# A change to a kernel

A Trainium2 kernel in raw Bass. Each change is traced through the code before it is run; then its result is given, and at the end why.

## The inputs

From the reference program:

~~~python
D_MODEL = 1024
BATCH = 1
SEQ = 1024
DEPTH = 1
HEAD_DIM = 64
N_ATT_HEADS = 6
N_KV_GROUPS = 2
ATT_WIDTH = N_ATT_HEADS * HEAD_DIM
KV_WIDTH = N_KV_GROUPS * HEAD_DIM
N_IDX_HEADS = 8
IDX_DIM = 32
TOPK_MAX = 256
Q_BLOCK = 128
CONV_CHANNELS = 384
SHORT_CONV_K = 3
N_CROSS_HEADS = 4
CROSS_WIDTH = N_CROSS_HEADS * HEAD_DIM
MEM_LEN = 256
N_BRANCHES = 3
D_FF = 2816
FFN_CONV_K = 3
ROPE_THETA = 500000.0
ROPE_FRACTION = 4
NORM_EPS = 1e-6
PROJ_SIZES = (ATT_WIDTH, KV_WIDTH, KV_WIDTH, N_IDX_HEADS * IDX_DIM, IDX_DIM, N_IDX_HEADS,
              3 * CONV_CHANNELS, CROSS_WIDTH, N_BRANCHES * D_MODEL)
PROJ_WIDTH = sum(PROJ_SIZES)
N_MIXERS = 2
N_MEM = 256
MEM_HEADS = 4
MEM_HD = 64
SB_HEADS = 12
SB_HD = 64
SB_BLOCK = 128
HG_HEADS = 6
HG_DK = 128
HG_DV = 128
HG_CHUNK = 64
D_FF_2 = 4 * D_MODEL
D_MIX = SB_HEADS * SB_HD + MEM_HEADS * MEM_HD
SB_PROJ = 3 * SB_HEADS * SB_HD + MEM_HEADS * MEM_HD
N_LAYERS_A = (DEPTH + N_MIXERS - 1) // N_MIXERS
LN_EPS = 1e-5
def setup_inputs(seed=0):
    out = dict(first_inputs(seed))
    for name, value in second_inputs(seed + 1).items():
        if name != "x":
            out[name + "_2"] = value
    return out
def setup_inputs(seed=0):
    import zlib
    import numpy as np
    out = dict(_drawn_inputs(seed))
    spreads = {}
    factors = {'b_gate': 8.0, 'g_mem': 8.0, 'g_ffn': 4.074, 'g_final': 2.702, 'ln_ffn_b_2': 2.782}
    for name, (base, spread) in spreads.items():
        noise = np.random.default_rng([zlib.crc32(name.encode()), seed]).standard_normal(out[name].shape)
        drawn = base * np.exp(spread * noise) if base else spread * noise
        out[name] = __import__('jax').numpy.asarray(drawn.astype(out[name].dtype))
    for name, factor in factors.items():
        out[name] = (out[name] * factor).astype(out[name].dtype)
    return out
~~~

## The kernel

This version passes the check below. Parts that the changes do not touch are left out, as marked.

~~~python
from contextlib import ExitStack
import numpy as np
import concourse.bass as bass
from concourse import mybir
F32 = mybir.dt.float32
F32R = mybir.dt.float32r
ACT = mybir.ActivationFunctionType
ALU = mybir.AluOpType
AX = mybir.AxisListType
P = 128
S = 1024
D = 1024
KB = D // P
TB = S // P
MEM = 256
HD = 64
ATT_H, GROUPS = 6, 2
IDX_H, IDX_D = 8, 32
TOPK = 256
CONV = 384
FF, FF2 = 2816, 4096
SB_H = 12
FB, FB2 = FF // P, FF2 // P
FG = 4
EPS_RMS, EPS_LN = 1e-6, 1e-5
ALPHA = 2.0 ** 0.25
SCALE = HD ** -0.5
IDX_SCALE = (IDX_H * IDX_D) ** -0.5
NEG = -1e30
TAKEN = -3e38
BIG_E = 2.0 ** 60
RAW = 2
T_KI = 0
T_QI = 1
T_K = 3
T_Q = 4
T_V = 7
T_MEM = 8
T_CONV = 14
T_GATE = 23
T_ATT = T_GATE + 4 * KB
T_WO = T_ATT + KB // 2
T_FF = T_WO + KB
FULL, REST = FB // FG, FB % FG
FF_TILES = 2 * FG + KB // 2
T_REST = T_FF + FULL * FF_TILES
T_MEM2 = T_REST + 2 * REST + KB // 2
T_SB = T_MEM2 + 6
T_OUT2 = T_SB + 3 * SB_H // 2
# ... lines 50 to 52 left out
TILES = T_FF2 + FF2_GROUPS * FF2_TILES
FF_USES = 2 * FG + KB
U_REST = T_FF + FULL * FF_USES
U_MEM2 = U_REST + 2 * REST + KB
U_SB = U_MEM2 + 6
# ... lines 58 to 66 left out
SMALL_N = _at
ROUNDS = TOPK // 8
IDX_STEPS = (TB - TOPK // P) * IDX_H
DSA_STEPS = TB * ATT_H
MATRICES = ("ident", "ones", "swap_att", "swap_idx", "rep_ki", "rep_swap_ki", "causal_q", "strict_add", "neg_later",
            "neg_earlier")
def stick_plan():
    return [(hh, th, a, max(0, a * P - 512 * th)) for th in range(2) for a in range(4 * th + 3, -1, -1)
            for hh in range(2)]
PLAN = stick_plan()
NS = len(PLAN)
BODY = 2 * NS
CARRIES = np.cumsum([PLAN[n % NS][2] > 0 for n in range(BODY)]).tolist()
BETWEEN = {0: (0, 0, 2), 1: (0, 2, 4), **{n: (0, n + 2, n + 3) for n in range(2, 6)},
           9: (1, 0, 2), 10: (1, 2, 4), 11: (1, 4, 6), 12: (1, 6, 7), 13: (1, 7, 8),
           15: (2, 0, 2), **{n: (2, n - 14, n - 13) for n in range(16, 22)}}
SUM_LAG, PV_LAG = 3, 5
COPY_V, TURN_V, SPLIT_V, COPY_K, COPY_Q = 6, 7, 8, 14, 22
def score_at(i):
    return P * (i * (i + 1) // 2)
def repeat(eng, n, body):
    body(0)
    with eng.Fori(1, n) as i:
        body(i)
def build(nc, io, out):
    with ExitStack() as ctx:
        base = (nc.sbuf_base + 31) // 32 * 32
        def at(name, shape, dtype, kib):
            return nc.alloc_sbuf_tensor_at(name, shape, dtype, offset=base + int(kib * 1024))
        def sem(name):
            return ctx.enter_context(nc.semaphore(name))
        def pair(name):
            return [sem(f"{name}{s}") for s in range(2)]
        raw = at("raw", [P, RAW, D], F32, 0)
        w_hi = at("w_hi", [P, 2, D], F32R, 8)
        w_lo = at("w_lo", [P, 2, D], F32R, 16)
        a_hi = at("a_hi", [P, KB, S], F32R, 24)
        a_lo = at("a_lo", [P, KB, S], F32R, 56)
        T = at("T", [P, 4, S], F32, 88)
# ... lines 106 to 110 left out
        zero = at("zero", [P, 8], F32, 111.75)
        Y0 = 112
# ... lines 113 to 142 left out
        sq_hi, sq_lo, sk_hi, sk_lo = (at(n, [P, 2, S], F32R, Y0 + 8 * m) for m, n in enumerate(("sq_hi", "sq_lo", "sk_hi",
                                                                                               "sk_lo")))
        sv_t = at("sv_t", [P, S], F32, Y0 + 32)
        stick_mats = at("stick_mats", [P, 4, P], F32R, Y0 + 36)
        ident_r, strict_r, later_r, earlier_r = (stick_mats[:, n, :] for n in range(4))
        sv_hi, sv_lo = (at(n, [P, 2, TB, P], F32R, Y0 + 70 + 8 * m) for m, n in enumerate(("sv_hi", "sv_lo")))
        stick_hi, stick_lo = (at(n, [P, 2, 512], F32R, Y0 + 86 + 4 * m) for m, n in enumerate(("stick_hi", "stick_lo")))
        sp_hi, sp_lo = (at(n, [P, 4, 512], F32R, Y0 + 94 + 8 * m) for m, n in enumerate(("sp_hi", "sp_lo")))
        def par(name, k=0):
            return small[:, SMALL[name] + k:SMALL[name] + k + 1]
        row_max, neg_max = tiny[:, 0:8], tiny[:, 8:16]
        row_sum, inv_sum = tiny[:, 16:24], tiny[:, 24:32]
        std, rstd = tiny[:, 32:40], tiny[:, 40:48]
        best = tiny[:, 48:96].rearrange("p (b e) -> p b e", e=8)
        taps_act, taps_dve = tiny[:, 96:96 + 6 * FG], tiny[:, 128:128 + 6 * FG]
        wi_f = tiny[:, 160:160 + TB * IDX_H].rearrange("p (i h) -> p i h", h=IDX_H)
        dense = ctx.enter_context(nc.psum_tensor("dense", [P, 2, S], F32))
        side = ctx.enter_context(nc.psum_tensor("side", [P, 2, S], F32))
        weights_loaded = [sem(f"weights_loaded{r}") for r in range(RAW)]
        weights_rounded, weights_split = sem("weights_rounded"), sem("weights_split")
        tile_done, first_done = sem("tile_done"), sem("first_of_two_done")
# ... lines 164 to 192 left out
        sp_round, sp_split = sem("softplus_rounded"), sem("softplus_split")
        later_ready, carried, arg_ready = sem("later_sums_ready"), sem("carried"), sem("exponent_ready")
        w_ready, w_round, w_split = sem("stick_weights_ready"), sem("stick_weights_rounded"), sem("stick_weights_split")
        pv_done, y_copied = sem("stick_pv_done"), sem("stick_heads_copied")
        x_spilled, x_returned = sem("x_spilled"), [sem(f"x_returned{n}") for n in range(2)]
        spill_gate = nc.dram_tensor("spill_gate", [KB, P, S], F32).ap()
        spill_x = nc.dram_tensor("spill_x", [P, KB, S], F32).ap()
        spill_part = nc.dram_tensor("spill_part", [KB, P, S], F32).ap()
        block = ctx.enter_context(nc.Block())
        def out_bank(hh, c0=0):
            return dense[:, 1, 512 * hh + c0:512 * hh + 512]
        def sum_bank(hh, c0=0):
            return side[:, 0, 512 * hh + c0:512 * hh + 512]
        def z_bank(n, c0=0):
            return side[:, 1, 512 * (n % 2) + c0:512 * (n % 2) + 512]
        def strip(t, n, c0):
            return t[:, (n % 4) // 2, (n % 2) * 512 + c0:(n % 2) * 512 + 512]
        def group_end(n):
            hh, th, a, _ = PLAN[n % NS]
            return 2 * (n // NS) + th if hh == 1 and a == 0 else None
        def emptied(eng, u, i=0, per=0):
            eng.wait_ge(sums_free[u % 2], i * (per // 2) + (u // 2 + 1))
        def meet(eng, me, count):
            count[0] += 1
            eng.drain().then_inc(met[me], 1)
            for other in met:
                if other != me:
                    eng.wait_ge(met[other], count[0])
        @block.sync
        def _(sp):
            sp.dma_start(x_in[:, :, :], io["x_t"]).then_inc(x_loaded, 16)
            sp.dma_start(small[:, :], io["small"]).then_inc(consts_in, 16)
            for r in range(RAW):
                sp.dma_start(raw[:, r, :], io["w_stream"][r]).then_inc(weights_loaded[r], 16)
            for name in MATRICES:
                sp.dma_start(mats[name][:, :], io[name]).then_inc(consts_in, 16)
            sp.dma_start(m_in[:, :, :], io["mem_t"]).then_inc(mem_loaded, 16)
            sp.dma_start(rope_tab[:, :, :], io["rope_tab"]).then_inc(consts_in, 16)
            with sp.Fori(1, TILES // RAW) as i:
                for r in range(RAW):
                    sp.wait_ge(weights_split, i * RAW + (r - RAW + 1))
                    sp.dma_start(raw[:, r, :], io["w_stream"][bass.ds(i * RAW + r, 1)].rearrange("a p k -> p (a k)")
                                 ).then_inc(weights_loaded[r], 16)
            for r in range(TILES % RAW):
                t = TILES // RAW * RAW + r
                sp.wait_ge(weights_split, t - RAW + 1)
                sp.dma_start(raw[:, r, :], io["w_stream"][t]).then_inc(weights_loaded[r], 16)
        CONSTS = 16 * (len(MATRICES) + 2)
        @block.gpsimd
        def _(pool):
            def split(t, r, loads):
                pool.wait_ge(weights_loaded[r], loads)
                pool.tensor_tensor(w_hi[:, r % 2, :], raw[:, r, :], zero[:, 0:1].broadcast_to([P, D]), ALU.add).then_inc(weights_rounded, 1)
                pool.wait_ge(weights_rounded, t + 1)
                pool.tensor_tensor(w_lo[:, r % 2, :], raw[:, r, :], w_hi[:, r % 2, :].bitcast(F32), ALU.subtract
                                   ).then_inc(weights_split, 1)
            pool.memset(zero[:, :], 0.0)
            pool.drain()
            for r in range(RAW):
                if r >= 2:
                    pool.wait_ge(tile_done, r - 1)
                split(r, r, 16)
            with pool.Fori(1, TILES // RAW) as i:
                for r in range(RAW):
                    pool.wait_ge(tile_done, i * RAW + (r - 1))
                    split(i * RAW + r, r, i * 16 + 16)
            for r in range(TILES % RAW):
                t = TILES // RAW * RAW + r
                pool.wait_ge(tile_done, t - 1)
                split(t, r, 16 * (TILES // RAW) + 16)
        @block.tensor
        def _(pe):
            met_n, norm_n = [0], {"sq": 0, "mean": 0, "diag": 0}
            def halves(psum, s, width=S):
                return [psum[:, s, c:min(c + 512, width)] for c in range(0, width, 512)]
            def product(slot, outs, hi, lo, blocks, at_block=0, ready=None, begin=0, end=True):
                for b in range(begin, blocks):
                    w = slice(P * (at_block + b), P * (at_block + b) + P)
# ... lines 271 to 280 left out
                return last
            def tile(t, u, hi=a_hi, lo=a_lo, blocks=KB, width=S, at_block=0, ready=None, i=0, per=(0, 0),
                     done=tile_done):
                s = u % 2
                if u >= 2:
                    pe.wait_ge(sums_free[s], i * (per[1] // 2) + u // 2)
                pe.wait_ge(weights_split, i * per[0] + (t + 1))
                product(t % 2, halves(dense, s, width), hi, lo, blocks, at_block, ready).then_inc(done, 1)
            def means(src, blocks, sem_ready):
                for k in range(KB):
                    pe.wait_ge(sem_ready, norm_n["sq"] + k + 1)
                    for b in range(blocks):
                        last = pe.matmul(side[:, 0, b:b + 1], src(k)[:, b * P:b * P + P], par("inv_d"),
                                         start=k == 0 and b == 0, stop=k == KB - 1, skip_group_check=True)
                    last.then_inc(squares_used if k < KB - 1 else mean_ready, 1)
            def spread(blocks):
                pe.wait_ge(diag_ready, norm_n["diag"] + 1)
                norm_n["diag"] += 1
                for b in range(blocks):
                    last = pe.matmul(side[:, 1, b * P:b * P + P], ones[:, :], T[:, 2, b * P:b * P + P], start=True,
                                     stop=True, skip_group_check=True)
                last.then_inc(spread_ready, 1)
            def rms(blocks):
                means(lambda k: T[:, k % 2, :], blocks, squares)
                norm_n["sq"] += KB
                spread(blocks)
            def layer_norm():
                pe.wait_ge(centred, norm_n["mean"] + 1)
                norm_n["mean"] += 1
                for k in range(KB):
                    for b in range(TB):
                        last = pe.matmul(side[:, 0, b:b + 1], x_res[:, k, b * P:b * P + P], par("inv_d"),
                                         start=k == 0 and b == 0, stop=k == KB - 1, skip_group_check=True)
                last.then_inc(mean_ready, 1)
                spread(TB)
                rms(TB)
# ... lines 317 to 320 left out
            def turn(n, src, matrices):
                for m, (v, matrix) in enumerate(matrices):
                    if m == 0:
                        emptied(pe, n)
                    if v >= 2:
                        pe.wait_ge(turn_free[v % 2], v // 2)
                    for c in range(0, S, 512):
                        last = pe.matmul(side[:, v % 2, c:c + 512], matrix[:, :], src[:, c:c + 512], start=True, stop=True)
                    last.then_inc(turned, 1)
# ... lines 330 to 358 left out
            def probs_turn(n, n0, blocks):
                pe.wait_ge(lg_p, n0 + n + 1)
                if n >= 2:
                    pe.wait_ge(lg_oc, n0 + n - 1)
                for b in range(blocks):
                    last = pe.transpose(dense[:, n % 2, b * P:b * P + P], T[:, n % 2, b * P:b * P + P], ident[:, :])
                last.then_inc(lg_t, 1)
# ... lines 366 to 406 left out
            def gate_blocks(i):
                for j in range(2):
                    for c in range(4):
                        t = T_GATE + 4 * j + c
                        if c < 3:
                            tile(t, t, i=i, per=(8, 8))
                        else:
                            tile(t, t, hi=yc_hi, lo=yc_lo, blocks=3, i=i, per=(8, 8), done=first_done)
                            if not isinstance(i, int):
                                pe.wait_ge(branch_free[j], i)
                            product(t % 2, halves(side, j), ym_hi, ym_lo, 2, at_block=3).then_inc(tile_done, 1)
# ... lines 418 to 451 left out
            def feed(t0, u0, ups, hidden, blocks, per, ready, n0):
                def group(i):
# ... lines 454 to 465 left out
                    for m in range(2):
                        product(t % 2, halves(dense, (u0 + ups + m) % 2), b_hi, b_lo, blocks, m * blocks, begin=blocks - 1
                                ).then_inc(tile_done if m else first_done, 1)
                    for c in range(1, KB // 2):
                        for m in range(2):
# ... lines 471 to 480 left out
            memory(T_MEM2, U_MEM2, m_hi, m_lo, parts["mem2"][1], qc2_f, TB + DSA_STEPS, 1)
            def project(i, p, c, begin, end, sums=dense[:, 0, :]):
                t = T_SB + 3 * p + c
                if begin == 0:
# ... lines 485 to 488 left out
                    if c == 2 and p:
                        pe.wait_ge(qk_split, i * 4 + (2 * p + 1))
                    pe.wait_ge(weights_split, i * 6 + (t + 1))
                last = product(t % 2, [sums[:, 0:512], sums[:, 512:S]], a_hi, a_lo, end, begin=begin, end=end == KB)
                if end == KB:
                    last.then_inc(tile_done, 1)
            def turn_values(i, p, sums=dense[:, 0, :]):
                pe.wait_ge(v_copied, i * 2 + (p + 1))
                for b in range(TB):
                    last = pe.transpose(sums[:, b * P:b * P + P], sv_t[:, b * P:b * P + P], ident[:, :])
                last.then_inc(v_turned, 1)
            def stick_pairs(i, end=False):
                for n in range(BODY + PV_LAG):
                    if n < BODY:
                        pr, (hh, th, a, c0) = n // NS, PLAN[n % NS]
                        r = slice(HD * hh, HD * hh + HD)
                        kb, tk = slice(a * P, a * P + P), slice(512 * th + c0, 512 * th + 512)
                        if n % NS == 0:
                            pe.wait_ge(qk_split, i * 4 + (2 * pr + 2))
                        if n >= 2:
                            pe.wait_ge(z_copied, i * BODY + (n - 1))
                        z = z_bank(n, c0)
                        if a >= 4 * th:
                            pe.matmul(z[:, 0:P], ident_r, strict_r, start=True, stop=False, skip_group_check=True)
                        pe.matmul(z, sk_hi[r, pr, kb], sq_hi[r, pr, tk], start=a < 4 * th, stop=False, skip_group_check=True)
                        pe.matmul(z, sk_hi[r, pr, kb], sq_lo[r, pr, tk], start=False, stop=False, skip_group_check=True)
                        pe.matmul(z, sk_lo[r, pr, kb], sq_hi[r, pr, tk], start=False, stop=True, skip_group_check=True
                                  ).then_inc(z_ready, 1)
                    if SUM_LAG < n <= BODY + SUM_LAG and PLAN[(n - SUM_LAG - 1) % NS][2] > 0:
                        m = n - SUM_LAG - 1
                        hh, th, a, c0 = PLAN[m % NS]
                        pe.wait_ge(arg_ready, i * BODY + (m + 1))
                        pe.matmul(sum_bank(hh, c0), earlier_r, sp_hi[:, m % 4, c0:512], start=False, stop=False,
                                  skip_group_check=True)
                        pe.matmul(sum_bank(hh, c0), earlier_r, sp_lo[:, m % 4, c0:512], start=False, stop=True,
                                  skip_group_check=True).then_inc(carried, 1)
                    if SUM_LAG <= n < BODY + SUM_LAG:
                        m = n - SUM_LAG
                        hh, th, a, c0 = PLAN[m % NS]
                        pe.wait_ge(sp_split, i * BODY + (m + 1))
                        pe.matmul(sum_bank(hh, c0), later_r, sp_hi[:, m % 4, c0:512], start=a == 4 * th + 3, stop=False,
                                  skip_group_check=True)
                        pe.matmul(sum_bank(hh, c0), later_r, sp_lo[:, m % 4, c0:512], start=False, stop=True,
                                  skip_group_check=True).then_inc(later_ready, 1)
                    if n >= PV_LAG:
                        m = n - PV_LAG
                        pr, (hh, th, a, c0) = m // NS, PLAN[m % NS]
                        first = a == 4 * th + 3
                        if first and m >= 2:
                            pe.wait_ge(y_copied, i * 8 + 2 * (2 * pr + th))
                        pe.wait_ge(w_split, i * BODY + (m + 1))
                        w_hi_m, w_lo_m = stick_hi[:, m % 2, c0:512], stick_lo[:, m % 2, c0:512]
                        o = out_bank(hh, c0)
                        pe.matmul(o, sv_hi[:, pr, a, :], w_hi_m, start=first, stop=False, skip_group_check=True)
                        pe.matmul(o, sv_hi[:, pr, a, :], w_lo_m, start=False, stop=False, skip_group_check=True)
                        pe.matmul(o, sv_lo[:, pr, a, :], w_hi_m, start=False, stop=a == 0, skip_group_check=True
                                  ).then_inc(pv_done, 1)
                    if n < BODY and not (end and n >= NS):
                        if n % NS in BETWEEN:
                            project(i, n // NS + 1, *BETWEEN[n % NS])
                        elif n % NS == TURN_V:
                            turn_values(i, n // NS + 1)
                pe.wait_ge(y_copied, i * 8 + 8)
# ... lines 552 to 570 left out
        def _(act):
            met_n, norm_n = [0], {"sq": 0, "used": 0, "mean": 0, "scaled": 0}
            def rms_squares(src, width):
                for k in range(KB):
                    if k >= 2:
                        act.wait_ge(squares_used, norm_n["used"] + k - 1)
                    act.activation(T[:, k % 2, 0:width], src(k), ACT.Square).then_inc(squares, 1)
                norm_n["used"] += KB - 1
                norm_n["mean"] += 1
            def root(blocks, eps):
                act.wait_ge(mean_ready, norm_n["mean"])
                act.activation(std[:, 0:blocks], side[:, 0, 0:blocks], ACT.Sqrt, bias=eps).then_inc(std_ready, 1)
            def round_scaled(dst, src, which, shift=None):
                for k in range(KB):
                    act.wait_ge(scaled, norm_n["scaled"] + k + 1)
                    if shift is not None:
                        act.activation(x_res[:, k, :], src(k), ACT.Identity, bias=par(shift, k)).then_inc(shifted, 1)
                        act.drain()
                        if dst is not None:
                            act.activation(dst[:, k, :], x_res[:, k, :], ACT.Copy).then_inc(parts[which][0], 1)
                    else:
                        act.activation(dst[:, k, :], src(k), ACT.Copy).then_inc(parts[which][0], 1)
                norm_n["scaled"] += KB
            act.wait_ge(consts_in, CONSTS)
# ... lines 595 to 647 left out
            def copy_turned(n, n0, width):
                act.wait_ge(lg_t, n0 + n + 1)
                if n >= 2:
                    act.wait_ge(lg_o, n0 + n - 1)
                act.activation(T[:, 2 + n % 2, 0:width], dense[:, n % 2, 0:width], ACT.Copy).then_inc(lg_tc, 1)
# ... lines 653 to 708 left out
            def fetch(j):
                act.dma_start(back[:, 2 * (j % 2), :], spill_gate[j]).then_inc(fetched[j % 2], 16)
                act.dma_start(back[:, 2 * (j % 2) + 1, :], spill_part[j]).then_inc(fetched[j % 2], 16)
# ... lines 712 to 714 left out
            for k in range(3):
                act.activation(ya_hi[:, k, :], ya_f[:, k, :], ACT.Copy).then_inc(parts["ya"][0], 1)
            for j in range(KB):
                act.wait_ge(merged_sum, j + 1)
                act.activation(a_hi[:, j, :], T[:, j % 2, :], ACT.Copy).then_inc(parts["merged"][0], 1)
                if j + 2 < KB:
                    fetch(j + 2)
# ... lines 722 to 725 left out
            act.wait_ge(mem2_loaded, 16)
            act.activation(m_hi[:, :, :], m_in[:, :, :], ACT.Copy).then_inc(parts["mem2"][0], 1)
            def gated(i, t0, n_f, f0, per):
                cols = SMALL["taps_ff"] + 6 * f0
# ... lines 730 to 733 left out
                for f in range(n_f):
                    for c in range(2):
                        t = t0 + 2 * f + c
                        u = gu[0] + 2 * f + c
                        act.wait_ge(tile_done, i * per + (t + 1))
                        slot = 2 * (f % 2) + c
                        if f >= 2 or not isinstance(i, int) or f0:
# ... lines 741 to 745 left out
                    act.wait_ge(product_ready, i * FG + (f0 + f + 1))
                    act.activation(b_hi[:, f, :], T[:, 2 * (f % 2), :], ACT.Copy).then_inc(parts["hidden"][0], 1)
            gu = [T_FF]
            repeat(act, FULL, lambda i: gated(i, T_FF, FG, 0, FF_TILES))
# ... lines 750 to 760 left out
            def take(i, p, c, sums=dense[:, 0, :]):
                act.wait_ge(tile_done, i * 6 + (T_SB + 3 * p + c + 1))
                if c == 0:
                    act.activation(sv_t[:, :], sums, ACT.Copy).then_inc(v_copied, 1)
                elif c == 1:
                    act.activation(sk_hi[:, p % 2, :], sums, ACT.Copy).then_inc(qk_rounded, 1)
                else:
                    act.activation(sq_hi[:, p % 2, :], sums, ACT.Copy, scale=SCALE).then_inc(qk_rounded, 1)
            def stick_pairs(i, end=False):
                def sp_strip(n):
                    return strip(T[:, 0:2, :], n, PLAN[n % NS][3])
                def z_strip(n):
                    return strip(T[:, 2:4, :], n, PLAN[n % NS][3])
                for n in range(BODY + SUM_LAG + 1):
                    if n > SUM_LAG:
                        w = n - SUM_LAG - 1
                        if w >= 2:
                            act.wait_ge(pv_done, i * BODY + (w - 1))
                        act.wait_ge(w_ready, i * BODY + (w + 1))
                        act.activation(stick_hi[:, w % 2, PLAN[w % NS][3]:512], z_strip(w), ACT.Copy).then_inc(w_round, 1)
                    if 2 <= n < BODY + 2:
                        m = n - 2
                        if m >= 4:
                            if PLAN[(m - 4) % NS][2] > 0:
                                act.wait_ge(carried, i * CARRIES[-1] + CARRIES[m - 4])
                            else:
                                act.wait_ge(later_ready, i * BODY + (m - 3))
                        act.wait_ge(sp_ready, i * BODY + (m + 1))
                        act.activation(sp_hi[:, m % 4, PLAN[m % NS][3]:512], sp_strip(m), ACT.Copy).then_inc(sp_round, 1)
                    if n < BODY:
                        act.wait_ge(z_ready, i * BODY + (n + 1))
                        act.activation(sp_strip(n), z_bank(n, PLAN[n % NS][3]), ACT.Exp).then_inc(e_ready, 1)
                    if 1 <= n <= BODY:
                        m = n - 1
                        act.wait_ge(e_clip, i * BODY + (m + 1))
                        act.activation(sp_strip(m), sp_strip(m), ACT.Ln, bias=1.0).then_inc(ln_ready, 1)
                    if n < BODY:
                        if n >= 4:
                            act.wait_ge(w_split, i * BODY + (n - 3))
                        act.activation(z_strip(n), z_bank(n, PLAN[n % NS][3]), ACT.Copy).then_inc(z_copied, 1)
                    if SUM_LAG <= n < BODY + SUM_LAG:
                        m = n - SUM_LAG
                        act.wait_ge(arg_ready, i * BODY + (m + 1))
                        act.activation(z_strip(m), z_strip(m), ACT.Exp).then_inc(w_ready, 1)
                    if n < BODY and not (end and n >= NS) and n % NS in (COPY_V, COPY_K, COPY_Q):
                        take(i, n // NS + 1, (COPY_V, COPY_K, COPY_Q).index(n % NS))
            for c in range(3):
# ... lines 808 to 815 left out
            for k in range(KB):
                act.activation(a_hi[:, k, :], y2_f[:, k, :], ACT.Copy).then_inc(parts["y2"][0], 1)
            meet(act, "act", met_n)
            def layer_norm(dst, which, shift):
# ... lines 820 to 833 left out
            def squared_relu(i):
                for f in range(FG):
                    act.wait_ge(squared, i * FG + (f + 1))
                    act.activation(b_hi[:, f, :], T[:, f, :], ACT.Copy).then_inc(parts["hidden2"][0], 1)
            repeat(act, FF2_GROUPS, squared_relu)
            meet(act, "act", met_n)
# ... lines 840 to 845 left out
        def _(dve):
            met_n, norm_n = [0], {"mean": 0, "std": 0, "spread": 0, "parts": 0, "shift": 0}
            def diagonals(values, blocks):
                for b in range(blocks):
                    last = dve.tensor_scalar(T[:, 2, b * P:b * P + P], ident[:, :], values[:, b:b + 1], None, ALU.mult)
                last.then_inc(diag_ready, 1)
                norm_n["spread"] += 1
                dve.wait_ge(spread_ready, norm_n["spread"])
            def inverse_std(blocks):
                norm_n["std"] += 1
                dve.wait_ge(std_ready, norm_n["std"])
                dve.reciprocal(rstd[:, 0:blocks], std[:, 0:blocks])
                dve.drain()
                diagonals(rstd, blocks)
            def low(dst, k, src, which, n):
                dve.wait_ge(parts[which][0], n)
                dve.tensor_tensor(dst[1], src, dst[0].bitcast(F32), ALU.subtract).then_inc(parts[which][1], 1)
            def scale_all(src, dst, gain, which, hi, lo, width, ring=0, lag=1):
                for k in range(KB + lag):
                    if k < KB:
                        if ring and k >= ring:
                            dve.wait_ge(parts[which][1], k - ring + 1)
                        dve.scalar_tensor_tensor(dst(k), src(k), par(gain, k), side[:, 1, 0:width], ALU.mult, ALU.mult
                                                 ).then_inc(scaled, 1)
                    if k >= lag and which is not None:
                        m = k - lag
                        low((hi[:, m, :], lo[:, m, :]), m, dst(m), which, m + 1)
# ... lines 873 to 880 left out
            def rotate(t, tab, dst, n_turned, v):
                dve.wait_ge(turned, n_turned)
                dve.tensor_tensor(T[:, 2 + t % 2, :], side[:, v % 2, :], rope_tab[:, tab + 1, :], ALU.mult
                                  ).then_inc(turn_free[v % 2], 1)
                dve.tensor_tensor(T[:, t % 2, :], T[:, t % 2, :], rope_tab[:, tab, :], ALU.mult)
                dve.drain()
                dve.tensor_tensor(dst, T[:, t % 2, :], T[:, 2 + t % 2, :], ALU.add).then_inc(roped, 1)
# ... lines 888 to 920 left out
            def topk_round():
                for i in range(TOPK // P, TB):
                    dve.max(best[:, i - TOPK // P, :], score[:, score_at(i):score_at(i + 1)])
                dve.drain()
                for i in range(TOPK // P, TB):
                    sc = score[:, score_at(i):score_at(i + 1)]
                    dve.match_replace(sc, best[:, i - TOPK // P, :], sc, TAKEN)
                dve.drain()
# ... lines 929 to 1031 left out
            def third(k):
                return T[:, (0, 1, 3)[k % 3], :]
# ... lines 1034 to 1039 left out
            def down(i, t0, u0, per, n0):
                for n in range(KB):
                    u = u0 + n
                    if n % 2 == 0:
                        dve.wait_ge(first_done, i * (KB // 2) + (n0 + n // 2 + 1))
                    else:
                        dve.wait_ge(tile_done, i * per + (t0 + n // 2 + 1))
                    dve.tensor_tensor(x_res[:, n, :], x_res[:, n, :], dense[:, u % 2, :], ALU.add
                                      ).then_inc(sums_free[u % 2], 1)
# ... lines 1049 to 1083 left out
            def take_values(i, p, sums=dense[:, 0, :]):
                values = sums.rearrange("p (b d) -> p b d", b=TB)
                hi, lo = sv_hi[:, p % 2, :, :], sv_lo[:, p % 2, :, :]
                dve.wait_ge(v_turned, i * 2 + (p + 1))
                dve.tensor_copy(hi, values).then_inc(v_rounded, 1)
                dve.wait_ge(v_rounded, i * 2 + (p + 1))
                dve.tensor_tensor(lo, values, hi.bitcast(F32), ALU.subtract).then_inc(v_split, 1)
            def take(i, p, c, sums=dense[:, 0, :]):
                dve.wait_ge(qk_rounded, i * 4 + (2 * p + c))
                if c == 1:
                    dve.tensor_tensor(sk_lo[:, p % 2, :], sums, sk_hi[:, p % 2, :].bitcast(F32), ALU.subtract
                                      ).then_inc(qk_split, 1)
                else:
                    dve.scalar_tensor_tensor(sq_lo[:, p % 2, :], sums, SCALE, sq_hi[:, p % 2, :].bitcast(F32),
                                             ALU.mult, ALU.subtract).then_inc(qk_split, 1)
            def stick_pairs(i, end=False):
                def sp_strip(n):
                    return strip(T[:, 0:2, :], n, PLAN[n % NS][3])
                def z_strip(n):
                    return strip(T[:, 2:4, :], n, PLAN[n % NS][3])
                for n in range(BODY + PV_LAG + 1):
                    e = n - PV_LAG - 1
                    if e >= 0 and group_end(e) is not None:
                        pr, th = divmod(group_end(e), 2)
                        tk = slice(512 * th, 512 * th + 512)
                        dve.wait_ge(pv_done, i * BODY + (e + 1))
                        for hh in range(2):
                            r = slice(HD * hh, HD * hh + HD)
                            dst = (y2_f[r, bass.ds(i * 2 + pr, 1), tk].rearrange("p a s -> p (a s)")
                                   if not isinstance(i, int) else y2_f[r, 2 * i + pr, tk])
                            dve.tensor_scalar(dst, out_bank(hh)[r, :], 1.0, None, ALU.mult).then_inc(y_copied, 1)
                    if 2 <= n < BODY + 2:
                        m = n - 2
                        c0 = PLAN[m % NS][3]
                        dve.wait_ge(sp_round, i * BODY + (m + 1))
                        dve.tensor_tensor(sp_lo[:, m % 4, c0:512], sp_strip(m), sp_hi[:, m % 4, c0:512].bitcast(F32),
                                          ALU.subtract).then_inc(sp_split, 1)
                    if SUM_LAG < n <= BODY + SUM_LAG:
                        w = n - SUM_LAG - 1
                        w0 = PLAN[w % NS][3]
                        dve.wait_ge(w_round, i * BODY + (w + 1))
                        dve.tensor_tensor(stick_lo[:, w % 2, w0:512], z_strip(w), stick_hi[:, w % 2, w0:512].bitcast(F32),
                                          ALU.subtract).then_inc(w_split, 1)
                    if SUM_LAG <= n < BODY + SUM_LAG:
                        m = n - SUM_LAG
                        hh, th, a, c0 = PLAN[m % NS]
                        dve.wait_ge(later_ready, i * BODY + (m + 1))
                        dve.tensor_tensor(z_strip(m), z_strip(m), sum_bank(hh, c0), ALU.add).then_inc(arg_ready, 1)
                    if n < BODY:
                        dve.wait_ge(e_ready, i * BODY + (n + 1))
                        dve.tensor_scalar(sp_strip(n), sp_strip(n), BIG_E, None, ALU.min).then_inc(e_clip, 1)
                    if 1 <= n <= BODY:
                        m = n - 1
                        dve.wait_ge(z_copied, i * BODY + (m + 1))
                        dve.wait_ge(ln_ready, i * BODY + (m + 1))
                        dve.tensor_tensor(sp_strip(m), sp_strip(m), z_strip(m), ALU.max).then_inc(sp_ready, 1)
                    if n < BODY and not (end and n >= NS):
                        if n % NS == SPLIT_V:
                            take_values(i, n // NS + 1)
                        if n % NS in (COPY_K, COPY_Q):
                            take(i, n // NS + 1, (COPY_K, COPY_Q).index(n % NS) + 1)
# ... lines 1145 to 1153 left out
            for n in range(KB):
                u = U_OUT2 + n
                if n in (0, 2):
                    dve.wait_ge(x_returned[n // 2], 16)
                dve.wait_ge(tile_done, T_OUT2 + n + 1)
                dve.scalar_tensor_tensor(x_res[:, n, :], x_res[:, n, :], ALPHA, dense[:, u % 2, :], ALU.mult, ALU.add
                                         ).then_inc(sums_free[u % 2], 1)
            meet(dve, "dve", met_n)
            def layer_norm(gain, which):
# ... lines 1163 to 1166 left out
                for k in range(KB):
                    dve.tensor_tensor(x_res[:, k, :], x_res[:, k, :], side[:, 1, :], ALU.subtract).then_inc(centred, 1)
                inverse_std(TB)
                for k in range(KB + 1):
# ... lines 1171 to 1183 left out
            def squared_relu(i):
                for f in range(FG):
                    u = U_FF2 + f
                    dve.wait_ge(tile_done, i * FF2_TILES + (T_FF2 + f + 1))
                    dve.tensor_scalar(T[:, f, :], dense[:, u % 2, :], 0.0, None, ALU.max)
                    dve.drain()
                    dve.tensor_tensor(T[:, f, :], dense[:, u % 2, :], T[:, f, :], ALU.mult).then_inc(squared, 1)
                    dve.drain().then_inc(sums_free[u % 2], 1)
                    dve.wait_ge(parts["hidden2"][0], i * FG + (f + 1))
                    dve.tensor_tensor(b_lo[:, f, :], T[:, f, :], b_hi[:, f, :].bitcast(F32), ALU.subtract
                                      ).then_inc(parts["hidden2"][1], 1)
                down(i, T_FF2 + FG, U_FF2 + FG, FF2_TILES, 12 + FULL * KB // 2 + KB // 2)
# ... lines 1196 to 1199 left out
def blocks_of(w, rows, cols):
    return np.stack([w[r][:, cols] for r in rows], axis=1)
# ... lines 1202 to 1204 left out
    def put(*parts):
        at = 0
        for w, rows, cols in parts:
            b = blocks_of(w, rows, cols)
            tiles[n[0], :, at:at + b.shape[1], :b.shape[2]] = b
            at += b.shape[1]
        n[0] += 1
    def rows(*ks):
        return [slice(P * k, P * k + P) for k in ks]
# ... lines 1214 to 1217 left out
    def cols(o, j=0):
        return slice(o + P * j, o + P * j + P)
# ... lines 1220 to 1271 left out
    def partner(d, half):
        return np.where(d % (8 * half) < half, d + half, d - half)
    def swap(half):
        m = np.zeros((P, P))
        turn = r[r % (8 * half) < 2 * half]
        m[partner(turn, half), turn] = 1
        return m
# ... lines 1279 to 1286 left out
    for n, half in ((0, 4), (2, 8)):
# ... lines 1288 to 1298 left out
    def put(name, a):
        s[:, SMALL[name]:SMALL[name] + a.shape[1]] = a
    def by_block(v):
        return v.reshape(-1, P).T
# ... lines 1303 to 1313 left out
def kernel(**inputs):
# ... lines 1315 to 1317 left out
    def turned(a):
        return np.ascontiguousarray(a[0].reshape(-1, KB, P).transpose(2, 1, 0))
# ... lines 1320 to 1322 left out
    io = {k: nc.dram_tensor("in_" + k, a.shape, F32, kind="ExternalInput").ap() for k, a in arrays.items()}
    out = nc.dram_tensor("out_t", (P, KB, S), F32, kind="ExternalOutput").ap()
# ... lines 1325 to 1329 left out
~~~

## The check

Each version is built for the chip and then run in the instruction-level simulator with its race detector on. The run must end, and the outputs must be finite and agree with the reference within bounds. A version can fail by a data race, a semaphore race, a deadlock, NaN or inf, wrong values, a read of memory that it has not written, or a refusal by the build. The simulator fills memory that was never written with NaN and refuses most reads of bytes that still belong to an earlier tile.

## Change 1, to the kernel above

~~~diff
--- before.py
+++ after.py
@@ -80,6 +80,7 @@
 BETWEEN = {0: (0, 0, 2), 1: (0, 2, 4), **{n: (0, n + 2, n + 3) for n in range(2, 6)},
            9: (1, 0, 2), 10: (1, 2, 4), 11: (1, 4, 6), 12: (1, 6, 7), 13: (1, 7, 8),
            15: (2, 0, 2), **{n: (2, n - 14, n - 13) for n in range(16, 22)}}
+SPLIT_STEPS = (1, 7, 15)
 SUM_LAG, PV_LAG = 3, 5
 COPY_V, TURN_V, SPLIT_V, COPY_K, COPY_Q = 6, 7, 8, 14, 22
 def score_at(i):
@@ -146,8 +147,10 @@
         stick_mats = at("stick_mats", [P, 4, P], F32R, Y0 + 36)
         ident_r, strict_r, later_r, earlier_r = (stick_mats[:, n, :] for n in range(4))
         sv_hi, sv_lo = (at(n, [P, 2, TB, P], F32R, Y0 + 70 + 8 * m) for m, n in enumerate(("sv_hi", "sv_lo")))
-        stick_hi, stick_lo = (at(n, [P, 2, 512], F32R, Y0 + 86 + 4 * m) for m, n in enumerate(("stick_hi", "stick_lo")))
-        sp_hi, sp_lo = (at(n, [P, 4, 512], F32R, Y0 + 94 + 8 * m) for m, n in enumerate(("sp_hi", "sp_lo")))
+        z_ring = at("z_ring", [P, 6, 512], F32, Y0 + 86)
+        sp_hi, sp_lo = (at(n, [P, 3, 512], F32R, Y0 + 98 + 6 * m) for m, n in enumerate(("sp_hi", "sp_lo")))
+        sp_ring = at("sp_ring", [P, 4, 512], F32, 88)
+        stick_hi, stick_lo = (at(n, [P, 2, 512], F32R, 96 + 4 * m) for m, n in enumerate(("stick_hi", "stick_lo")))
         def par(name, k=0):
             return small[:, SMALL[name] + k:SMALL[name] + k + 1]
         row_max, neg_max = tiny[:, 0:8], tiny[:, 8:16]
@@ -205,8 +208,10 @@
             return side[:, 0, 512 * hh + c0:512 * hh + 512]
         def z_bank(n, c0=0):
             return side[:, 1, 512 * (n % 2) + c0:512 * (n % 2) + 512]
-        def strip(t, n, c0):
-            return t[:, (n % 4) // 2, (n % 2) * 512 + c0:(n % 2) * 512 + 512]
+        def sp_strip(n):
+            return sp_ring[:, n % 4, PLAN[n % NS][3]:512]
+        def z_strip(n):
+            return z_ring[:, n % 6, PLAN[n % NS][3]:512]
         def group_end(n):
             hh, th, a, _ = PLAN[n % NS]
             return 2 * (n // NS) + th if hh == 1 and a == 0 else None
@@ -252,14 +257,50 @@
                 if r >= 2:
                     pool.wait_ge(tile_done, r - 1)
                 split(r, r, 16)
-            with pool.Fori(1, TILES // RAW) as i:
-                for r in range(RAW):
-                    pool.wait_ge(tile_done, i * RAW + (r - 1))
-                    split(i * RAW + r, r, i * 16 + 16)
-            for r in range(TILES % RAW):
-                t = TILES // RAW * RAW + r
+            def split_tiles(begin, end):
+                with pool.Fori(begin // RAW, end // RAW) as i:
+                    for r in range(RAW):
+                        pool.wait_ge(tile_done, i * RAW + (r - 1))
+                        split(i * RAW + r, r, i * 16 + 16)
+            def split_quarter(t, i, q):
+                half = slice(q % 2 * 512, q % 2 * 512 + 512)
+                raw_t, hi, lo = raw[:, t % RAW, half], w_hi[:, t % 2, half], w_lo[:, t % 2, half]
+                if q == 0:
+                    pool.wait_ge(weights_loaded[t % RAW], i * (6 // RAW * 16) + 16 * (t // RAW + 1))
+                    pool.wait_ge(tile_done, i * 6 + (t - 1))
+                if q == 2:
+                    pool.wait_ge(weights_rounded, i * 6 + (t + 1))
+                done = None
+                if q < 2:
+                    done = pool.tensor_tensor(hi, raw_t, zero[:, 0:1].broadcast_to([P, 512]), ALU.add)
+                else:
+                    done = pool.tensor_tensor(lo, raw_t, hi.bitcast(F32), ALU.subtract)
+                if q % 2:
+                    done.then_inc(weights_rounded if q == 1 else weights_split, 1)
+            def stick_pairs(i, end=False):
+                for n in range(BODY + SUM_LAG + 1):
+                    if 2 <= n < BODY + 2:
+                        m, c0 = n - 2, PLAN[(n - 2) % NS][3]
+                        pool.wait_ge(sp_round, i * BODY + (m + 1))
+                        pool.tensor_tensor(sp_lo[:, m % 3, c0:512], sp_strip(m), sp_hi[:, m % 3, c0:512].bitcast(F32),
+                                           ALU.subtract).then_inc(sp_split, 1)
+                    if n > SUM_LAG:
+                        m, c0 = n - SUM_LAG - 1, PLAN[(n - SUM_LAG - 1) % NS][3]
+                        pool.wait_ge(w_round, i * BODY + (m + 1))
+                        pool.tensor_tensor(stick_lo[:, m % 2, c0:512], z_strip(m), stick_hi[:, m % 2, c0:512].bitcast(F32),
+                                           ALU.subtract).then_inc(w_split, 1)
+                    if n < BODY:
+                        for c, at_step in enumerate(SPLIT_STEPS):
+                            if 0 <= n % NS - at_step < 4 and not (end and n >= NS and c):
+                                split_quarter(T_SB + 3 * (n // NS + 1) + c + 1, i, n % NS - at_step)
+            split_tiles(RAW, T_SB + 4)
+            with pool.Fori(0, SB_H // 4 - 1) as i:
+                stick_pairs(i)
+            stick_pairs(SB_H // 4 - 1, end=True)
+            split_tiles(T_OUT2 + 2, TILES // RAW * RAW)
+            for t in range(TILES // RAW * RAW, TILES):
                 pool.wait_ge(tile_done, t - 1)
-                split(t, r, 16 * (TILES // RAW) + 16)
+                split(t, t % RAW, 16 * (t // RAW) + 16)
         @block.tensor
         def _(pe):
             met_n, norm_n = [0], {"sq": 0, "mean": 0, "diag": 0}
@@ -518,17 +559,17 @@
                         m = n - SUM_LAG - 1
                         hh, th, a, c0 = PLAN[m % NS]
                         pe.wait_ge(arg_ready, i * BODY + (m + 1))
-                        pe.matmul(sum_bank(hh, c0), earlier_r, sp_hi[:, m % 4, c0:512], start=False, stop=False,
+                        pe.matmul(sum_bank(hh, c0), earlier_r, sp_hi[:, m % 3, c0:512], start=False, stop=False,
                                   skip_group_check=True)
-                        pe.matmul(sum_bank(hh, c0), earlier_r, sp_lo[:, m % 4, c0:512], start=False, stop=True,
+                        pe.matmul(sum_bank(hh, c0), earlier_r, sp_lo[:, m % 3, c0:512], start=False, stop=True,
                                   skip_group_check=True).then_inc(carried, 1)
                     if SUM_LAG <= n < BODY + SUM_LAG:
                         m = n - SUM_LAG
                         hh, th, a, c0 = PLAN[m % NS]
                         pe.wait_ge(sp_split, i * BODY + (m + 1))
-                        pe.matmul(sum_bank(hh, c0), later_r, sp_hi[:, m % 4, c0:512], start=a == 4 * th + 3, stop=False,
+                        pe.matmul(sum_bank(hh, c0), later_r, sp_hi[:, m % 3, c0:512], start=a == 4 * th + 3, stop=False,
                                   skip_group_check=True)
-                        pe.matmul(sum_bank(hh, c0), later_r, sp_lo[:, m % 4, c0:512], start=False, stop=True,
+                        pe.matmul(sum_bank(hh, c0), later_r, sp_lo[:, m % 3, c0:512], start=False, stop=True,
                                   skip_group_check=True).then_inc(later_ready, 1)
                     if n >= PV_LAG:
                         m = n - PV_LAG
@@ -767,26 +808,16 @@
                 else:
                     act.activation(sq_hi[:, p % 2, :], sums, ACT.Copy, scale=SCALE).then_inc(qk_rounded, 1)
             def stick_pairs(i, end=False):
-                def sp_strip(n):
-                    return strip(T[:, 0:2, :], n, PLAN[n % NS][3])
-                def z_strip(n):
-                    return strip(T[:, 2:4, :], n, PLAN[n % NS][3])
-                for n in range(BODY + SUM_LAG + 1):
-                    if n > SUM_LAG:
-                        w = n - SUM_LAG - 1
-                        if w >= 2:
-                            act.wait_ge(pv_done, i * BODY + (w - 1))
-                        act.wait_ge(w_ready, i * BODY + (w + 1))
-                        act.activation(stick_hi[:, w % 2, PLAN[w % NS][3]:512], z_strip(w), ACT.Copy).then_inc(w_round, 1)
+                for n in range(BODY + SUM_LAG):
                     if 2 <= n < BODY + 2:
                         m = n - 2
-                        if m >= 4:
-                            if PLAN[(m - 4) % NS][2] > 0:
-                                act.wait_ge(carried, i * CARRIES[-1] + CARRIES[m - 4])
+                        if m >= 3:
+                            if PLAN[(m - 3) % NS][2] > 0:
+                                act.wait_ge(carried, i * CARRIES[-1] + CARRIES[m - 3])
                             else:
-                                act.wait_ge(later_ready, i * BODY + (m - 3))
+                                act.wait_ge(later_ready, i * BODY + (m - 2))
                         act.wait_ge(sp_ready, i * BODY + (m + 1))
-                        act.activation(sp_hi[:, m % 4, PLAN[m % NS][3]:512], sp_strip(m), ACT.Copy).then_inc(sp_round, 1)
+                        act.activation(sp_hi[:, m % 3, PLAN[m % NS][3]:512], sp_strip(m), ACT.Copy).then_inc(sp_round, 1)
                     if n < BODY:
                         act.wait_ge(z_ready, i * BODY + (n + 1))
                         act.activation(sp_strip(n), z_bank(n, PLAN[n % NS][3]), ACT.Exp).then_inc(e_ready, 1)
@@ -795,10 +826,10 @@
                         act.wait_ge(e_clip, i * BODY + (m + 1))
                         act.activation(sp_strip(m), sp_strip(m), ACT.Ln, bias=1.0).then_inc(ln_ready, 1)
                     if n < BODY:
-                        if n >= 4:
-                            act.wait_ge(w_split, i * BODY + (n - 3))
+                        if n >= 6:
+                            act.wait_ge(w_split, i * BODY + (n - 5))
                         act.activation(z_strip(n), z_bank(n, PLAN[n % NS][3]), ACT.Copy).then_inc(z_copied, 1)
-                    if SUM_LAG <= n < BODY + SUM_LAG:
+                    if n >= SUM_LAG:
                         m = n - SUM_LAG
                         act.wait_ge(arg_ready, i * BODY + (m + 1))
                         act.activation(z_strip(m), z_strip(m), ACT.Exp).then_inc(w_ready, 1)
@@ -1097,10 +1128,6 @@
                     dve.scalar_tensor_tensor(sq_lo[:, p % 2, :], sums, SCALE, sq_hi[:, p % 2, :].bitcast(F32),
                                              ALU.mult, ALU.subtract).then_inc(qk_split, 1)
             def stick_pairs(i, end=False):
-                def sp_strip(n):
-                    return strip(T[:, 0:2, :], n, PLAN[n % NS][3])
-                def z_strip(n):
-                    return strip(T[:, 2:4, :], n, PLAN[n % NS][3])
                 for n in range(BODY + PV_LAG + 1):
                     e = n - PV_LAG - 1
                     if e >= 0 and group_end(e) is not None:
@@ -1112,18 +1139,12 @@
                             dst = (y2_f[r, bass.ds(i * 2 + pr, 1), tk].rearrange("p a s -> p (a s)")
                                    if not isinstance(i, int) else y2_f[r, 2 * i + pr, tk])
                             dve.tensor_scalar(dst, out_bank(hh)[r, :], 1.0, None, ALU.mult).then_inc(y_copied, 1)
-                    if 2 <= n < BODY + 2:
-                        m = n - 2
-                        c0 = PLAN[m % NS][3]
-                        dve.wait_ge(sp_round, i * BODY + (m + 1))
-                        dve.tensor_tensor(sp_lo[:, m % 4, c0:512], sp_strip(m), sp_hi[:, m % 4, c0:512].bitcast(F32),
-                                          ALU.subtract).then_inc(sp_split, 1)
                     if SUM_LAG < n <= BODY + SUM_LAG:
                         w = n - SUM_LAG - 1
-                        w0 = PLAN[w % NS][3]
-                        dve.wait_ge(w_round, i * BODY + (w + 1))
-                        dve.tensor_tensor(stick_lo[:, w % 2, w0:512], z_strip(w), stick_hi[:, w % 2, w0:512].bitcast(F32),
-                                          ALU.subtract).then_inc(w_split, 1)
+                        if w >= 2:
+                            dve.wait_ge(pv_done, i * BODY + (w - 1))
+                        dve.wait_ge(w_ready, i * BODY + (w + 1))
+                        dve.tensor_copy(stick_hi[:, w % 2, PLAN[w % NS][3]:512], z_strip(w)).then_inc(w_round, 1)
                     if SUM_LAG <= n < BODY + SUM_LAG:
                         m = n - SUM_LAG
                         hh, th, a, c0 = PLAN[m % NS]
~~~

### Trace

1. The hunks in order.
 - Constants: adds `SPLIT_STEPS = (1, 7, 15)`.
 - Buffers: `z_ring` (6 slots) at Y0+86, `sp_hi`/`sp_lo` cut to 3 slots at Y0+98 and Y0+104, `sp_ring` (4 slots) at 88, `stick_hi`/`stick_lo` at 96 and 100.
 - Helpers: `strip` becomes shared `sp_strip` (n % 4) and `z_strip` (n % 6).
 - Pool: the single split loop becomes `split_tiles`, `split_quarter` and a Pool `stick_pairs`. It touches `raw`, `w_hi`, `w_lo`, `weights_rounded`, `weights_split`, `sp_split` and `w_split`.
 - PE: `m % 4` becomes `m % 3` on `sp_hi`/`sp_lo`.
 - Act: loses the `stick_hi` rounding, waits on m-3 for the 3-slot ring, and uses `w_split` at n-5 for the 6-slot ring.
 - DVE: loses both low-part subtractions and gains the `stick_hi` copy, with the `pv_done` wait.

2. Bytes. A [P, 512] F32 slot is 2 KiB. `sp_ring` is 8 KiB, 88 to 96. `stick_hi` and `stick_lo` are 4 KiB each, 96 to 104, which is exactly the 16 KiB of `T`. `z_ring` is 12 KiB, Y0+86 to Y0+98. `sp_hi` and `sp_lo` at 6 KiB each end at Y0+110, where the old `sp_lo` also ended (94+8+8). No growth and no overlap inside the new set.

3. Can Act overwrite `sp_ring[:, n % 4]` while Pool still reads strip n-4? The Exp of step n waits `z_ready` >= n+1. PE issues that score product after its step n-1, where it ran `pe.wait_ge(sp_split, i * BODY + (m + 1))` with m = n-4, that is sp_split >= n-3. That increment belongs to Pool's subtraction of strip n-4. For n = 4: sp_split >= 1, strip 0. Ordered through PE.

4. `sp_hi` with 3 slots: for m = 3, Act waits for entry 0. PLAN[0] is (0, 0, 3, 384), so `carried` >= CARRIES[0] = 1, reached at PE step 4, while Act asks in its step 5. For entries with a = 0 the wait is `later_ready` >= m-2, the product of entry m-3. Those products follow `sp_split`, so Pool's read of `sp_hi` is covered too.

5. `z_ring` with 6 slots: at n = 6 Act waits `w_split` >= 1, Pool's read of strip 0; DVE's read precedes it through `w_round`. `stick_hi` slot w % 2 is rewritten only after `pv_done` >= w-1, the product of w-2. `stick_lo` is written after `w_round` w+1, so it inherits that. All of Pool's operands are SBUF, so the rule in the Trainium skill's PSUM page against GpSimd in PSUM is kept.

6. Which tiles does Pool now split, and in which order? From the printed constants: T_GATE = 23, T_ATT = 23+32 = 55, T_WO = 59, T_FF = 67. FB = 22, FULL = 5, REST = 2, FF_TILES = 12. T_REST = 67+60 = 127, T_MEM2 = 127+4+4 = 135, T_SB = 141, T_OUT2 = 141+18 = 159.
 - The head loop splits tiles 0 and 1.
 - `split_tiles(RAW, T_SB + 4)` is `Fori(2 // 2, 145 // 2)` = Fori(1, 72). The old loop `Fori(1, TILES // RAW)` was followed by the tiles from `TILES // RAW * RAW`, and `repeat` runs body(0) then Fori(1, n), so the end is exclusive. Trips 1 to 71 give tiles 2 to 143.
 - In the Pool `stick_pairs`, `T_SB + 3 * (n // NS + 1) + c + 1` with i = 0, n // NS = 0 gives 145, 146, 147; with n // NS = 1 it gives 148, 149, 150. With i = 1: 151 to 156. With i = 2: 157, 158, 159 and, from the `c` condition under `end`, only 160.

7. Is tile 144 split anywhere? Loop one ends at 143 and the quarters begin at 145. The head and `split_tiles(T_OUT2 + 2, ...)`, which starts at 161 // 2 = 80, tile 160, do not include it either. Tile 144 is never split, and 160 would be split twice. The odd bound 145 is floored by `end // RAW`.

8. Who needs tile 144? PE at step n = 0 has BETWEEN[0] = (0, 0, 2), so it calls `project(0, 1, 0, 0, 2)` with t = T_SB + 3 = 144. It runs `pe.wait_ge(weights_split, i * 6 + (t + 1))`, that is 145. After tiles 0 to 143 the count is 144. Part of `project` is left out, but this wait is printed and reached for p = 1, c = 0; hidden waits can only add to it.

9. Could Pool's quarters raise the count to 145 under another tile's name? NS = 8 + 16 = 24, so tile 145 has quarter 0 at Pool step 1, 1 at step 2, 2 at step 3 and 3 at step 4. Quarter 0 waits `tile_done` >= 144, met by tile 143, and the load of raw slot 1, which the sync queue issues at `weights_split` >= 144. Both can be met. But Pool step 2 first runs `pool.wait_ge(sp_round, 1)`.
 - `sp_round` 1 comes from Act step 2. Act step 1 must first pass `act.wait_ge(z_ready, 2)`.
 - z_ready 2 comes from PE step 1, behind PE's wait in step 0 for 145.
 So PE waits for Pool, Pool for Act, and Act for PE.

10. Even past that circle, quarter 2 waits `weights_rounded` >= 146, while the count after quarter 1 is 144 + 1 = 145. Its increments too are one short, so Pool would stop at step 3 before any `weights_split` for tile 145.

11. Does another fault precede this? Up to the stop, Act has only written sp slot 0 (the same bytes as before, 88 to 90 KiB) and z slot 0 at Y0+86. The earlier owner of those Y0 bytes is in lines left out; the old `stick_hi` lay there, first written by Act as well. No race appears in the printed lines ahead of the stall.

12. Forecast: the rings and their moved waits hold together. The Pool schedule skips tile 144, and the first projection inside the pair loop waits for its split on every schedule. The run should stop with PE at `weights_split` >= 145, Pool at `sp_round` >= 1 and Act at `z_ready` >= 2. The double split of tile 160 lies beyond that point and is not reached.

Verdict before the run: it deadlocks (chance of passing: 3 in 100).

### Result

The version deadlocked.

~~~text
DeadlockException: Deadlock detected!
simulate(): machine quiescent with 47 timeline(s) still parked — deadlock:
  core 0 I-11615: parked on SemWait { wait: SyncWait { sync_type: semaphore, id: 195, ant_name: Some("z_ready"), wait_mode: sem_ge_reg, wait_value: None, wait_reg: Some("Activation_tmp_11612") }, receive_overhead_ns: 8 }
  core 0 I-14732: parked on SemWait { wait: SyncWait { sync_type: semaphore, id: 196, ant_name: Some("exp_z_ready"), wait_mode: sem_ge_reg, wait_value: None, wait_reg: Some("DVE_tmp_14729") }, receive_overhead_ns: 7 }
  core 0 I-16207: parked on SemWait { wait: SyncWait { sync_type: semaphore, id: 103, ant_name: Some("weights_split"), wait_mode: sem_ge_reg, wait_value: None, wait_reg: Some("SP_tmp_138") }, receive_overhead_ns: 0 }
  core 0 I-218: parked on SemWait { wait: SyncWait { sync_type: semaphore, id: 200, ant_name: Some("softplus_rounded"), wait_mode: sem_ge_reg, wait_value: None, wait_reg: Some("Pool_tmp_215") }, receive_overhead_ns: 35 }
[cut]
~~~

## Trying a fix

Steps 7 to 9 found this: tile 144 is never split. `z_ready` is Act's parked line, `softplus_rounded` Pool's; the `weights_split` line printed is the sync queue's, and PE's is cut. The same floor in the tail splits tile 160 twice; both boundaries need an odd-tile split.

~~~diff
--- before.py
+++ after.py
@@ -294,9 +294,13 @@
                             if 0 <= n % NS - at_step < 4 and not (end and n >= NS and c):
                                 split_quarter(T_SB + 3 * (n // NS + 1) + c + 1, i, n % NS - at_step)
-            split_tiles(RAW, T_SB + 4)
+            split_tiles(RAW, T_SB + 3)
+            pool.wait_ge(tile_done, T_SB + 2)
+            split(T_SB + 3, (T_SB + 3) % RAW, 16 * ((T_SB + 3) // RAW + 1))
             with pool.Fori(0, SB_H // 4 - 1) as i:
                 stick_pairs(i)
             stick_pairs(SB_H // 4 - 1, end=True)
-            split_tiles(T_OUT2 + 2, TILES // RAW * RAW)
+            pool.wait_ge(tile_done, T_OUT2 + 1)
+            split(T_OUT2 + 2, (T_OUT2 + 2) % RAW, 16 * ((T_OUT2 + 2) // RAW + 1))
+            split_tiles(T_OUT2 + 3, TILES // RAW * RAW)
             for t in range(TILES // RAW * RAW, TILES):
                 pool.wait_ge(tile_done, t - 1)
~~~

The loop covers tiles 2 to 143, the added split 144, the quarters 145 to 160, the second added split 161, and the tail starts at 162. Tile 144 waits for `tile_done` 143 and slot 0's load 73; tile 161 waits for 160 and slot 1's load 81. Quarter waits lie behind earlier PE steps. The remaining risk is a reader in left-out lines that the moved buffers disturb, or a second fault inside the pair loop. Chance of passing: 84 in 100.

The patched version passed the check.

The pass confirms that the two single-tile splits and the moved tail start close the gap, and that no second fault shows in the pair loop or the tail; the patched version was not run on a chip. The patch cures the fault: every tile is now split once, in order. It keeps the rings and quarters and gives up no part of the change. The run tested both boundary repairs together, so neither is proven alone.

## Why change 1 failed

The rule comes from the code: `weights_split` is one count over a numbered stream, so a wait for `t + 1` needs an increment for each tile up to t, and a dropped tile leaves each later count one short until an extra split makes it up. Before the change, the head loop split tiles 0 and 1, and one loop from 1 to `TILES // RAW` and its remainder split all the others. A chip would hang as well, since the Trainium skill's page on debugging hangs names unsatisfiable semaphore waits as a cause.

The trace in hindsight. The forecast was right. Steps 6 to 8 decided it, step 9 gave the circle, and these hold. The failing run settles that `split_quarter` does not rescue tile 144. Step 10's second stop, `weights_rounded` at 145 against 146, was not reached in that run, and the repair removes it too. The double split of tile 160 was likewise not reached, and the patched version lacks it. Step 8 leaned on the partly left-out `project`, but its deciding wait is printed. Step 11 left open who owned the Y0 bytes earlier; the patched version keeps that layout and passes the check.

To carry over. When one loop over a numbered stream is cut into ranges run by different routines, list the first and last item of each range with real constants. Floor division of an odd bound can drop one item and repeat another, and each counted wait from the dropped item up to the repeated one then falls one short.
